# A change to a kernel

A Trainium2 kernel in raw Bass. Each change is traced through the code before it is run; then its result is given, and at the end why.

## The inputs

From the reference program:

~~~python
D_MODEL = 1024
BATCH = 1
SEQ = 512
DEPTH = 1
D_RNN = 1280
RNN_BLOCKS = 10
RNN_BW = D_RNN // RNN_BLOCKS
CONV_W = 4
LRU_C = 8.0
N_HEADS = 8
HEAD_DIM = 128
D_ATT = N_HEADS * HEAD_DIM
KV_RANK = 256
IDX_HEADS = 8
IDX_DIM = 64
TOPK_MAX = 256
Q_BLOCK = 128
IDX_SCALE = IDX_DIM ** -0.5 * IDX_HEADS ** -0.5
ATT_SCALE = HEAD_DIM ** -0.5
N_GROUPS = 4
EXP_PER_GROUP = 8
N_EXPERTS = N_GROUPS * EXP_PER_GROUP
TOP_K_INNER = 2
D_EXPERT = 512
MOE_BLOCK = 128
N_BRANCH = 2
EPS = 1e-6
SPLITS = (D_RNN, D_RNN, D_ATT, KV_RANK, IDX_HEADS * IDX_DIM, IDX_DIM, IDX_HEADS, N_BRANCH * D_MODEL)
D_IN = sum(SPLITS)
DEPTH_2 = 2
GRID_W = 64
NA_HEADS = 8
NA_HEAD_DIM = 64
NA_WIDTH = NA_HEADS * NA_HEAD_DIM
NA_WIN_ROWS = 8
NA_WIN_COLS = 16
NA_COL_BLOCK = NA_WIN_COLS
NA_KEY_COL_BLOCK = 2 * NA_WIN_COLS
DIFF_HEADS = 4
DIFF_HEAD_DIM = 64
DIFF_QK_WIDTH = DIFF_HEADS * 2 * DIFF_HEAD_DIM
DIFF_V_WIDTH = DIFF_HEADS * 2 * DIFF_HEAD_DIM
MLA_HEADS = 8
MLA_NOPE_DIM = 64
MLA_V_DIM = 64
def setup_inputs(seed=0):
    out = dict(first_inputs(seed))
    for name, value in second_inputs(seed + 1).items():
        if name != "x":
            out[name + "_2"] = value
    return out
def setup_inputs(seed=0):
    import zlib
    import numpy as np
    out = dict(_drawn_inputs(seed))
    spreads = {}
    factors = {'b_mod': 3.206,
     'norm1_g': 5.235,
     'conv_b': 6.79,
     'b_rg_a': 8.0,
     'b_rg_x': 8.0,
     'kv_norm_g': 8.0,
     'norm2_g': 7.306,
     'b_group': 7.373,
     'b_expert': 8.0,
     'final_g': 5.48,
     'b_gate_2': 8.0,
     'na_rpb_2': 8.0,
     'diff_lambda_2': 6.224,
     'diff_subln_g_2': 8.0,
     'mla_q_norm_g_2': 8.0,
     'mla_kv_norm_g_2': 8.0,
     'w_mla_qb_2': 5.013,
     'w_mla_kvb_2': 2.988}
    for name, (base, spread) in spreads.items():
        noise = np.random.default_rng([zlib.crc32(name.encode()), seed]).standard_normal(out[name].shape)
        drawn = base * np.exp(spread * noise) if base else spread * noise
        out[name] = __import__('jax').numpy.asarray(drawn.astype(out[name].dtype))
    for name, factor in factors.items():
        out[name] = (out[name] * factor).astype(out[name].dtype)
    return out
~~~

## The kernel

This version passes the check below. Parts that the changes do not touch are left out, as marked.

~~~python
from contextlib import ExitStack
import math
import numpy as np
import concourse.bass as bass
from concourse import mybir
P = 128
SEQ = 512
D = 1024
DC = D // P
NQB = SEQ // P
D_RNN = 1280
RC = D_RNN // P
CONV_W = 4
LRU_C = 8.0
HEADS = 8
KV_RANK = 256
KVC = KV_RANK // P
# ... lines 18 to 27 left out
LN_EPS = 1e-5
# ... lines 29 to 32 left out
LAYERS = 2
D_FF = 2816
FFC = D_FF // P
# ... lines 36 to 38 left out
DN_ALPHA = (2 * LAYERS) ** 0.25
ROPE_THETA = 500000.0
MQ_RANK = 384
MQC = MQ_RANK // P
MLA_QK = 96
NA_SCALE = 64 ** -0.5
DIFF_SCALE = 64 ** -0.5
MLA_SCALE = MLA_QK ** -0.5
NA_KEYS = [(0, 2), (0, 3), (1, 4), (2, 4)]
EARLY = 3
MIXED = ((("o", 0), ("g", 0)), (("o", 1), ("g", 1)), (("o", 2), ("o", 3)), (("o", 4), ("g", 2)), (("o", 5), ("o", 6)), (("o", 7),))
CHUNKS = 16
# ... lines 51 to 66 left out
def stream_plan():
    gates = [(f"{name}{m}", n * CHUNKS) for m in range(MG_SLOTS) for name, n in (("mg", 1), ("mod", MOD_SLOTS // MG_SLOTS))]
    first = [("xr", RC * DC), ("rg", 2 * RC), ("ckv", KVC * DC), ("qi", 4 * DC), ("ki", DC),
# ... lines 70 to 88 left out
    two, size = place(layer, 0)
# ... lines 90 to 110 left out
class Bank:
    def __init__(self, ps, banks, full, free):
        self.ps, self.banks, self.full, self.free = ps, banks, full, free
        self.made, self.took = 0, 0
    def claim(self, pe):
        if self.made >= 2:
            pe.wait_ge(self.free, self.made - 1)
        b = self.banks[self.made % 2]
        self.made += 1
        return self.ps[:, b, :]
    def take(self, eng):
        b = self.banks[self.took % 2]
        self.took += 1
        eng.wait_ge(self.full, self.took)
        return self.ps[:, b, :]
def build(nc, xT, crow, wmod, wfirst, wlayers, consts, vectors, brow, lamv, rpb, w13, w2, out):
    one, end1, two, size2 = stream_plan()
# ... lines 128 to 138 left out
    with ExitStack() as ctx:
        def at(name, kb, shape, dt=F32):
            return nc.alloc_sbuf_tensor_at(name, shape, dt, offset=(nc.sbuf_base + 31) // 32 * 32 + int(kb * 1024))
        def sem(name):
            return ctx.enter_context(nc.semaphore(name))
        hT = at("hT", 0, [P, DC, SEQ])
# ... lines 145 to 154 left out
        def V(name):
            a, b = vcol[name]
            return vec[:, a:b]
        ident, ones = K("ident"), K("ones")
# ... lines 159 to 170 left out
        n_var, n_rec, n_inv = sm(NQB), sm(NQB), sm(NQB)
# ... lines 172 to 188 left out
        acc = at("acc", 187, [P, SEQ])
# ... lines 190 to 247 left out
        x_hi = at("x_hi", 0, [P, DC, SEQ], F32R)
        x_lo = [at("xa_lo", 165, [P, DC, SEQ], F32R), at("xf_lo", 16, [P, DC, SEQ], F32R)]
        x_lo_f = [at("xa_lo_f", 165, [P, DC, SEQ]), uT]
# ... lines 251 to 261 left out
        ps = ctx.enter_context(nc.psum_tensor("ps", [P, 8, SEQ], F32))
        const_in, late_in, vec_in, x_in, c_in = (sem(n) for n in ("const_in", "late_in", "vec_in", "x_in", "c_in"))
        rest_in = sem("rest_in")
        x_back, a_lo_rdy = sem("x_back"), sem("a_lo_rdy")
        w_in = [sem(f"w_in{i}") for i in range(SLOTS)]
        w_used, hi_rdy, lo_rdy, t_rdy, y_hi_rdy, o2_rdy = (sem(n) for n in ("w_used", "hi_rdy", "lo_rdy", "t_rdy", "y_hi_rdy", "o2_rdy"))
        A = Bank(ps, (0, 1), sem("a_full"), sem("a_free"))
        B = Bank(ps, (2, 3), sem("b_full"), sem("b_free"))
        dve_step, pool_step = sem("dve_step"), sem("pool_step")
        c_silu, mod_used, pad_rdy = (sem(n) for n in ("c_silu", "mod_used", "pad_rdy"))
        mod_in = [sem(f"mod_in{q}") for q in range(4)]
        squared, sq_added, norm_var, norm_rstd, u_rdy = sem("squared"), sem("sq_added"), sem("norm_var"), sem("norm_rstd"), sem("u_rdy")
        inv_rdy = sem("inv_rdy")
# ... lines 275 to 289 stand in the diff
        part_in = [sem(f"part_in{k}") for k in range(12)]
        used13, used2 = [sem(f"used13_{a}") for a in range(2)], [sem(f"used2_{a}") for a in range(2)]
        sil_done, hid_done, ht_full, ht_done = (sem(n) for n in ("sil_done", "hid_done", "ht_full", "ht_done"))
        y_done, y_stored = [sem(f"y_done{a}") for a in range(2)], [sem(f"y_stored{a}") for a in range(2)]
# ... lines 294 to 309 stand in the diff
            cnt[key] += 1
            eng.wait_ge(s, cnt[key])
        def chunk(pe, c, n=1):
            slot = c // CHUNKS
            if slot != plan["at"]:
                assert not plan["owed"]
                passed = slot - plan["at"] - 1 if plan["at"] >= 0 else 0
                if passed:
                    plan["mod"] += passed
                    pe.wait_ge(mod_used, 1 + plan["mod"])
                plan["owed"] = 1 + passed if plan["at"] >= 0 else 0
                plan["at"] = slot
                q = split_no(slot)
                if q is None:
                    pe.wait_ge(w_in[slot % SLOTS], 16 * (slot // SLOTS + 1))
                else:
                    pe.wait_ge(lo_rdy, q + 1)
            return views(c, n)
        def views(c, n=1):
            slot, o = c // CHUNKS, (c % CHUNKS) * P
# ... lines 330 to 333 left out
        def said(ins):
            if plan["owed"]:
                ins.then_inc(w_used, 1)
                plan["owed"] -= 1
        def tile(pe, bank, c0, rhs, nk, m=P, wait=None):
# ... lines 339 to 346 left out
        def tile3(pe, bank, c0, hi, lo, nk, m=P, wait=None):
            for k in range(nk):
                wh, wl = chunk(pe, c0 + k)
                if wait is not None:
                    wait(k)
                said(pe.matmul(bank, wh[:, 0:m], hi[:, k, :], start=(k == 0), stop=False))
                pe.matmul(bank, wh[:, 0:m], lo[:, k, :], start=False, stop=False)
                ins = pe.matmul(bank, wl[:, 0:m], hi[:, k, :], start=False, stop=(k == nk - 1))
            return ins
# ... lines 356 to 376 left out
        def norm_pe(pe, n):
            squares_pe(pe, n)
            spread_pe(pe)
        def squares(act, X, n, wait=None):
            for c in range(n):
                if wait is not None:
                    wait(c)
                k = cnt["sq_a"]
                if k >= 2:
                    act.wait_ge(sq_added, k - 1)
                act.activation(sqb[:, k % 2, :], X[:, c, :], ACT.Square).then_inc(squared, 1)
                cnt["sq_a"] += 1
        def square_for_pe(act, x):
# ... lines 390 to 392 left out
            act.activation(sqb[:, k % 2, :], x, ACT.Square).then_inc(sq_made, 1)
            cnt["made"] += 1
        def weights_hi(act, c, ahead=2):
            slot = c // CHUNKS
            end = n_slots1 if slot < n_slots1 else n_slots1 + LAYERS * n_slots2
            upto = sum(g <= slot for g in split) + ahead
            while cnt["hi"] < min(upto, len(split)) and split[cnt["hi"]] < min(slot + SLOTS - 1, end):
                q, g = cnt["hi"], split[cnt["hi"]]
                act.wait_ge(w_in[g % SLOTS], 16 * (g // SLOTS + 1))
                if q >= HI_SLOTS:
                    act.wait_ge(w_used, split[q - HI_SLOTS] + 1)
                act.activation(w_hi[:, q % HI_SLOTS, :], wring[:, g % SLOTS, :], ACT.Copy).then_inc(hi_rdy, 1)
                cnt["hi"] += 1
        def weights_lo(pool, slot, pieces=1):
            q = split_no(slot)
            if q is not None:
                pool.wait_ge(hi_rdy, q + 1)
                n = CHUNKS * P // pieces
                for o in range(0, CHUNKS * P, n):
# ... lines 412 to 417 stand in the diff
                act.wait_ge(t_rdy, cnt["t_a"])
                act.activation(x_hi[:, c, :], x_lo_f[b[1]][:, c, :], ACT.Identity, bias=b[0][:, c:c + 1]).then_inc(y_hi_rdy, 1)
        def root(act):
            cnt["nv_a"] += 1
            act.wait_ge(norm_var, cnt["nv_a"])
            act.activation(n_inv, n_rec, ACT.Sqrt).then_inc(norm_rstd, 1)
        def sum_squares(dve, n):
            for c in range(n):
                sum_square(dve, c)
        def sum_square(dve, c):
                k = cnt["sq_d"]
# ... lines 429 to 441 left out
        def root_of_var(dve):
            dve.reciprocal(n_rec, n_var).then_inc(norm_var, 1)
            cnt["nv_d"] += 1
            dve.wait_ge(norm_rstd, cnt["nv_d"])
            after(dve, dve.tensor_tensor(n_var, n_var, n_inv, ALU.mult), dve_step, "dstep")
            after(dve, dve.tensor_tensor(n_var, n_var, n_inv, ALU.mult), dve_step, "dstep")
            after(dve, dve.tensor_scalar(n_var, n_var, -0.5, 1.5, ALU.mult, ALU.add), dve_step, "dstep")
            dve.tensor_tensor(n_inv, n_inv, n_var, ALU.mult).then_inc(inv_rdy, 1)
        def spread(dve):
            dve.tensor_copy(rstd, B.take(dve)).then_inc(B.free, 1)
            dve.wait_ge(B.free, B.took)
        def inverse_var(dve, width, eps):
            inverse_root(dve, width, eps)
            spread(dve)
        rstd = acc[:]
        def free_bank_b(dve):
            dve.engine_nop().then_inc(B.free, 1)
        def add_up(dve, X, c):
# ... lines 460 to 488 stand in the diff
                t = x_lo_f[to][:, c, :]
                dve.wait_ge(y_hi_rdy, cnt["t_d"] + c + 1)
                dve.scalar_tensor_tensor(out=x_lo[to][:, c, :], in0=t, scalar=b[:, c:c + 1], in1=x_hi[:, c, :].bitcast(F32),
                                         op0=ALU.add, op1=ALU.subtract).then_inc(rdy, 1)
            for c in range(DC):
                y = x_lo_f[to][:, c, :]
                dve.scalar_tensor_tensor(out=y, in0=X[:, c, :], scalar=g[:, c:c + 1], in1=scale, op0=ALU.mult, op1=ALU.mult).then_inc(t_rdy, 1)
                if c >= 1:
                    low(c - 1)
            low(DC - 1)
            cnt["t_d"] += DC
# ... lines 500 to 508 left out
        def woven(pe, c0, x, tiles, start, units):
            state = {}
            def fill(i):
# ... lines 512 to 517 left out
                for k in range(u * n, (u + 1) * n):
                    wh, wl = chunk(pe, c0 + t * DC + k)
# ... lines 520 to 525 left out
        def units_pe(pe, units, ready, Pb=Pb, fill=None):
# ... lines 527 to 555 left out
        def units_dve(dve, units, Pb=Pb, Lb=Lb, between=None):
# ... lines 557 to 564 left out
            def divide(h, q):
# ... lines 566 to 568 left out
                b, to = at_work["b"], o2[r:r + 64, h // 2, n]
# ... lines 570 to 603 left out
        def units_act(act, units, sums, Pb=Pb, PTs=(PT,), Lb=Lb, gates=None, between=None, pv_before=None):
# ... lines 605 to 641 left out
        def na_units():
            units, i0 = [], 0
            for h in range(HEADS):
# ... lines 645 to 651 left out
                def total(pe, h=h, r=r):
                    b = B.claim(pe)
                    x, width = PT2s[h % 2], max(hi - lo for lo, hi in NA_KEYS)
                    for j in range(width):
# ... lines 656 to 659 left out
                        for n in wide:
                            lo, hi = NA_KEYS[n]
# ... lines 662 to 688 left out
        for h in range(HEADS):
            for qb in range(NQB):
                dsa.append({"nk": qb + 1, "qb": qb, "h": h, "scale": DSA_SCALE, "summed": False,
                            "q": qT[:, h, qb * P:(qb + 1) * P], "k": kT[:, h, 0:(qb + 1) * P]})
                def bias(dve, h=h, qb=qb):
# ... lines 694 to 709 left out
        U_DSA = HEADS * NQB
        U_LAYER = 2 * HEADS * NQB
        def layer_pe(pe, l):
            base = {name: end1 + l * size2 + c for name, c in two.items()}
            xa, xf = (x_hi, x_lo[0]), (x_hi, x_lo[1])
            def out_tile(c0, branch, m):
# ... lines 716 to 738 stand in the diff
            assert B.made == B2 + l * B_LAYER, (B.made, B2)
            units_pe(pe, na_units(), lambda i: pe.wait_ge(A.free, A.made) if i == 0 else None, P2, woven(pe, base["na_g"], xa, DC, 3, 4))
            for m in range(DC):
                out_tile(base["na_o"] + 4 * m, 0, m)
            values(base["df_v"])
            def turn(perm, m, n=P):
# ... lines 745 to 747 left out
            for m in range(8):
                tile3(pe, A.claim(pe), base["df_qk"] + m * DC, *xa, DC).then_inc(A.full, 1)
# ... lines 750 to 752 left out
            pe.wait_ge(B.free, B.made)
            pe.wait_ge(roped, l * 16 + 8)
# ... lines 755 to 808 left out
            for h in range(0, HEADS, 2):
                tile(pe, A.claim(pe), base["kvb_k"] + (h // 2) * KVC, ckv2, KVC).then_inc(A.full, 1)
            for s_ in range(NQB):
                b = A.claim(pe)
                for k in range(KVC):
                    ins = pe.matmul(b, ckv2[:, k, s_ * P:(s_ + 1) * P], chunk(pe, base["kvb_v"] + 4 * k, 4), start=(k == 0), stop=(k == KVC - 1))
                    if k < KVC - 1:
                        said(ins)
                ins.then_inc(A.full, 1)
            pe.wait_ge(roped, l * 16 + 16)
            pe.wait_ge(keys_rdy, l + 1)
            assert B.made == B2 + l * B_LAYER + B_MLA, (B.made - B2, B_MLA)
            units_pe(pe, mla_units(), lambda i: pe.wait_ge(A.free, A.made) if i == 0 else None, P2,
                     woven(pe, base["ml_g"], xa, DC - EARLY, 7, 4))
            for m in range(DC):
                out_tile(base["ml_o"] + 4 * m, 2, m)
# ... lines 825 to 841 stand in the diff
            base = {name: end1 + l * size2 + c for name, c in two.items()}
            def gate(to, branch, m):
                act.activation(to, A.take(act), ACT.Tanh, scale=0.5, bias=half_b[l][:, branch * DC + m:branch * DC + m + 1]).then_inc(A.free, 1)
            def na_gates(i):
                if i >= 6 and i % 4 == 2:
                    gate(uT[:, (i - 6) // 4, :], 0, (i - 6) // 4)
            def na_weights(i):
                if i % 8 == 5:
                    weights_hi(act, base["na_g"] + (i // 8) * CHUNKS)
# ... lines 851 to 877 left out
            for i in range(U + 3):
                if i < U:
# ... lines 880 to 882 left out
                    for a in range(2):
                        act.wait_ge(pair_mx, 2 * k + a + 1)
                        act.activation(P2[:, 2 * (k % 2) + a, :], ps[:, pair_banks[k % 2][a], :], ACT.Exp,
                                       bias=negmax[:, 2 * (k % 2) + a:2 * (k % 2) + a + 1], scale=DIFF_SCALE,
# ... lines 887 to 924 left out
            for h in range(HEADS):
                if h >= 2:
                    act.wait_ge(roped, l * 16 + 8 + h - 1)
                copy(raw[0:MLA_QK, h % 2, :], MLA_QK)
            weights_hi(act, base["kvb_k"])
            act.wait_ge(merged_rdy, (3 * l + 2) * DC)
            for h in range(0, HEADS, 2):
                b = A.take(act)
# ... lines 933 to 935 left out
                copy(vM[:, s_, :])
            units_act(act, mla_units(), None, P2, (PT2,), gates=ml_gates, between=ml_weights, pv_before=B2 + l * B_LAYER + B_MLA)
            for m in (0, 4):
                weights_hi(act, base["ml_o"] + 4 * m)
            for m in range(DC):
                act.wait_ge(branches_in, l * DC + m + 1)
# ... lines 942 to 961 stand in the diff
            def merge(n, m):
                k = (3 * l + n) * DC + m
                g = (uT[:, m, :], df_gate[:, m, :], ml_gate[m])[n]
                STT(out=g, in0=g, scalar=1.0, in1=B.take(dve), op0=ALU.add, op1=ALU.mult).then_inc(B.free, 1)
                dve.wait_ge(B.free, B.took)
                if n == 0:
                    dve.engine_nop().then_inc(merged_rdy, 1)
                elif n == 1:
                    TT(uT[:, m, :], uT[:, m, :], g, ALU.add).then_inc(merged_rdy, 1)
                else:
                    if m == 0:
                        dve.wait_ge(merged_rdy, k)
                    TT(uT[:, m, :], uT[:, m, :], g, ALU.add).then_inc(branches_in, 1)
                    if m >= 1:
                        merged_low(m - 1)
            def merged_low(m):
                dve.wait_ge(m_hi_rdy, l * DC + m + 1)
                STT(out=m_lo[:, m, :], in0=uT[:, m, :], scalar=0.5, in1=m_hi[:, m, :].bitcast(F32), op0=ALU.mult, op1=ALU.subtract).then_inc(merged_rdy, 1)
# ... lines 980 to 1030 left out
            for n, parts in enumerate(MIXED):
# ... lines 1032 to 1037 left out
                elif n in (2, 4):
                    X, c_n, g = ((cq, MQC, V(f"mq_g{l}")), (ckv2, KVC, V(f"mkv_g{l}")))[n // 4]
                    spread(dve)
                    for c in range(c_n):
                        STT(out=X[:, c, :], in0=X[:, c, :], scalar=g[:, c:c + 1], in1=rstd, op0=ALU.mult, op1=ALU.mult).then_inc(lat_rdy, 1)
            x = krT[64:MLA_QK, :]
            t = raw[64:MLA_QK, 0, :]
            TT(t, B.take(dve)[64:MLA_QK, :], K("sin_m")[64:MLA_QK, :], ALU.mult).then_inc(B.free, 1)
            step(TT(x, x, K("cos_m")[64:MLA_QK, :], ALU.mult))
            dve.wait_ge(B.free, B.took)
            TT(x, x, t, ALU.add).then_inc(kr_rdy, 1)
            dve.wait_ge(kr_rdy, l + 1)
            dve.tensor_copy(k96[64:MLA_QK, :, :], krT[64:MLA_QK, :].unsqueeze(1).broadcast_to((32, HEADS, SEQ))).then_inc(keys_rdy, 1)
            for h in range(HEADS):
                dve.wait_ge(A.free, a + h + 1)
                rope(raw[0:MLA_QK, h % 2, :], q96[0:MLA_QK, h, :], K("cos_m")[0:MLA_QK, :], K("sin_m")[0:MLA_QK, :], MLA_QK).then_inc(roped, 1)
            a += HEADS + HEADS // 2 + NQB
            units_dve(dve, mla_units(), P2)
            a += DC - EARLY
            heads_split()
            dve.wait_ge(A.free, a)
# ... lines 1059 to 1074 stand in the diff
                dve.wait_ge(B.free, B.took)
                step(dve.tensor_copy(g_hi[:, m, :], g_f[:, m, :]))
# ... lines 1077 to 1093 stand in the diff
        def _(sp):
            for q in range(4):
                if q == 1:
                    sp.dma_start(vec[:], vectors).then_inc(vec_in, 16)
                    sp.dma_start(cs[:, 0:late[0]], consts[:, 0:late[0]]).then_inc(const_in, 16)
                if q == 2:
                    sp.dma_start(hT[:], xT).then_inc(x_in, 16)
                sp.dma_start(wmodS[:, 4 * q:4 * q + 4, :], wmod[:, 4 * q:4 * q + 4, :]).then_inc(mod_in[q], 16)
            for s in range(n_slots1):
                if s == SLOTS:
                    sp.dma_start(cs[:, late[1]:], consts[:, late[1]:]).then_inc(rest_in, 16)
                if s >= SLOTS:
                    sp.wait_ge(w_used, s - SLOTS + 1)
                if s == one["out"] // CHUNKS + 1:
                    sp.dma_start(xS[:], xT).then_inc(x_back, 16)
                sp.dma_start(wring[:, s % SLOTS, :], wfirst[s]).then_inc(w_in[s % SLOTS], 16)
# ... lines 1110 to 1131 left out
            sp.dma_start(cs[:, late[0]:late[1]], consts[:, late[0]:late[1]]).then_inc(late_in, 16)
            sp.wait_ge(route_rdy, 1)
            over = sp.value_load(overI[0:1, 0:1], min_val=0, max_val=1)
            with sp.If(over):
# ... lines 1136 to 1141 left out
                sp.wait_ge(used2[1], 2 * MOE_ALL)
            sp.wait_ge(used2[1], 2 * MOE_PAIRS)
            for r in range(NQB):
                sp.wait_ge(rows_back[r], 32)
            for l in range(LAYERS):
                for s in range(n_slots2):
                    g = n_slots1 + l * n_slots2 + s
# ... lines 1149 to 1155 stand in the diff
        def _(pool):
            pool.dma_start(csil, crow.partition_broadcast(P)).then_inc(c_in, 16)
            pool.wait_ge(mod_used, 1)
            pool.memset(xr[:, :, 0:CONV_W - 1], 0.0).then_inc(pad_rdy, 1)
            pool.memset(zeros[:], 0).then_inc(pool_step, 1)
            pool.wait_ge(pool_step, 1)
            pool.dma_start(table.rearrange("(p b) o -> p (b o)", p=P), zeros[:]).then_inc(table_clear, 16)
            pool.dma_start(browS, brow).then_inc(brow_in, 16)
            def better_root(n):
                step = lambda ins: after(pool, ins, pool_fix, "pfix")
# ... lines 1166 to 1213 left out
            for l in range(LAYERS):
                def table_in(h):
                    k = l * HEADS + h
                    if h >= 2:
                        pool.wait_ge(near_rdy, k - 1)
                    pool.dma_start(rp[:, h % 2, :], rpb[l, h]).then_inc(rp_in, 16)
                def near_bias(h):
                    k = l * HEADS + h
                    pool.wait_ge(rp_in, 16 * (k + 1))
                    if h + 1 < HEADS:
                        table_in(h + 1)
                    if h >= 2:
                        pool.wait_ge(mx_rdy, U_DSA + l * U_LAYER + 4 * (h - 1))
                    m = K("na_mask").rearrange("p (t c) -> p t c", c=16)
                    i0 = 0
                    for n, (lo, hi) in enumerate(NA_KEYS):
                        w = hi - lo
                        ins = pool.tensor_tensor(
                            near[:, h % 2, i0 * P:(i0 + w) * P].rearrange("p (t r c) -> p t r c", r=GRID_ROWS, c=16),
                            rp[:, h % 2, (lo - n + 1) * P:(hi - n + 1) * P].rearrange("p (t r c) -> p t r c", r=GRID_ROWS, c=16),
# ... lines 1234 to 1242 stand in the diff
                    if slot in (4, 5):
                        near_bias(slot - 4)
                    for h in {attention + 3: (2, 3), attention + 4: (4, 5, 6), attention + 5: (7,)}.get(slot, ()):
                        near_bias(h)
                    weights_lo(pool, n_slots1 + l * n_slots2 + slot, 4 if slot in beside_pairs else 1)
        @block.scalar
        def _(act):
# ... lines 1250 to 1252 left out
            act.activation(s_abs, V("lam"), ACT.Abs).then_inc(sp_rdy, 1)
# ... lines 1254 to 1258 left out
            for n in range(RC):
                weights_hi(act, one["xr"] + n * DC)
                act.activation(xr[:, n, CONV_W - 1:CONV_W - 1 + SEQ], A.take(act), ACT.Copy).then_inc(A.free, 1)
# ... lines 1262 to 1302 left out
            for m in range(2 * DC):
                weights_hi(act, one[f"mg{m // 2}"] + (m % 2) * DC)
                to = mixT if m < DC else gb
# ... lines 1306 to 1401 left out
        def _(dve):
# ... lines 1403 to 1443 left out
            after(dve, dve.tensor_scalar(hsp, hsp, LRU_C, None, ALU.mult), dve_step, "dstep")
# ... lines 1445 to 1448 left out
                after(dve, dve.tensor_scalar(rnn[:, n, :], xr[:, n, 0:SEQ], cw[:, n:n + 1], cb[:, n:n + 1], ALU.mult, ALU.add), dve_step, "dstep")
# ... lines 1450 to 1459 left out
                after(dve, dve.tensor_scalar(t[:, 1, :], t[:, 1, :], 0.5, 0.5, ALU.mult, ALU.add), dve_step, "dstep")
# ... lines 1461 to 1521 left out
            c0 = K("causal")
            after(dve, dve.tensor_scalar(sel[:, 0, :], c0, MASKED / OUT_OF_SIGHT, None, ALU.mult), dve_step, "dstep")
# ... lines 1524 to 1553 left out
                after(dve, dve.tensor_tensor(mixT[:, m, :], mixT[:, m, :], gb[:, m, :], ALU.add), dve_step, "dstep")
                after(dve, dve.tensor_copy(mix_hi[:, m, :], mixT[:, m, :]), dve_step, "dstep")
# ... lines 1556 to 1567 left out
                    after(dve, dve.tensor_tensor(both[:], ident[:, 0:GROUPS + EXPERTS], ident[:, 64:64 + GROUPS + EXPERTS], ALU.add), dve_step, "dstep")
# ... lines 1569 to 1573 left out
            TT, TS, STT = dve.tensor_tensor, dve.tensor_scalar, dve.scalar_tensor_tensor
# ... lines 1575 to 1670 left out
            dve.tensor_copy(bexpI[:], T("be")).then_inc(route_rdy, 1)
# ... lines 1672 to 1765 left out
        def _(pe):
# ... lines 1767 to 1835 left out
            for m in range(DC):
                tile3(pe, B.claim(pe), one["att_out"] + m * DC, a_hi, a_lo, DC,
                      wait=(lambda k: pe.wait_ge(a_lo_rdy, k + 1)) if m == 0 else None).then_inc(B.full, 1)
            for m in range(DC):
                tile3(pe, B.claim(pe), one["out"] + m * DC, mix_hi, mix_lo, DC,
                      wait=(lambda k: pe.wait_ge(mix2_rdy, k + 1)) if m == 0 else None).then_inc(B.full, 1)
# ... lines 1842 to 1958 left out
def _chunks(w, nk=None):
    k, m = w.shape
    return w.reshape(k // P, P, m // P, P).transpose(2, 0, 1, 3).reshape(-1, P, P)
# ... lines 1962 to 2007 left out
    for n_, (lo, hi) in enumerate(NA_KEYS):
# ... lines 2009 to 2019 left out
def _arrays(i):
    one, end1, two, size2 = stream_plan()
# ... lines 2022 to 2024 left out
    parts = {n: _chunks(part[n]) for n in ("xr", "gr", "q", "ckv", "qi", "mg")}
# ... lines 2026 to 2040 left out
    first = _stream(one, end1, parts)
    layers = []
    for l in range(LAYERS):
# ... lines 2044 to 2046 left out
        parts = {n: _chunks(part[n]) for n in ("na_qk", "df_qk", "cq", "mckv")}
        parts["na_v"], parts["df_v"] = _blocks(part["na_v"]), _blocks(part["df_v"])
        parts["kr"] = _chunks(_wide(np.concatenate([part["mckv"][:, 192:], part["kr"]], 1)))
        for b, name in enumerate(("na", "df", "ml")):
            parts[name + "_g"] = _chunks(part["gate"][:, b * D:(b + 1) * D])
            parts[name + "_o"] = _chunks(i["w_branch_2"][l, b])
# ... lines 2053 to 2056 left out
        for m in range(EARLY):
            parts[f"ml_g{m}"] = ml_g[m * DC:(m + 1) * DC]
        qb = i["w_mla_qb_2"][l].reshape(MQ_RANK, HEADS, MLA_QK)
        parts["qb"] = np.concatenate([_chunks(_wide(qb[:, h])) for h in range(HEADS)])
        kvb = i["w_mla_kvb_2"][l].reshape(256, HEADS, 2, 64)
        parts["kvb_k"] = _chunks(kvb[:, :, 0].reshape(256, 512))
# ... lines 2063 to 2069 stand in the diff
    names = {"b_mod": "b_mod", "norm1_g": "norm1_g", "conv_w": "conv_w", "conv_b": "conv_b", "b_rg_a": "b_rg_a",
             "b_rg_x": "b_rg_x", "lam": "lru_lambda", "kv_g": "kv_norm_g", "norm2_g": "norm2_g", "final_g": "final_g",
             "ln_in_g": "ln_in_g_2", "ln_in_b": "ln_in_b_2"}
    per = {"b_gate": "b_gate_2", "subln": "diff_subln_g_2", "mq_g": "mla_q_norm_g_2", "mkv_g": "mla_kv_norm_g_2",
           "ln1_g": "ln1_g_2", "ln1_b": "ln1_b_2", "ln2_g": "ln2_g_2", "ln2_b": "ln2_b_2"}
    vectors = np.zeros((P, n), np.float32)
    for name, (a, b) in vcol.items():
        v = i[names[name]] if name in names else i[per[name[:-1]]][int(name[-1])]
        vectors[:, a:b] = _columns(np.asarray(v).reshape(-1))
    rpb = np.zeros((LAYERS, HEADS, P, 3, GRID_ROWS, 16), np.float32)
# ... lines 2080 to 2111 left out
~~~

## The check

Each version is built for the chip and then run in the instruction-level simulator with its race detector on. The run must end, and the outputs must be finite and agree with the reference within bounds. A version can fail by a data race, a semaphore race, a deadlock, NaN or inf, wrong values, a read of memory that it has not written, or a refusal by the build. The simulator fills memory that was never written with NaN and refuses most reads of bytes that still belong to an earlier tile.

## Change 1, to the kernel above

~~~diff
--- before.py
+++ after.py
@@ -275,15 +275,15 @@
         a_coef, sp_rdy = sem("a_coef"), sem("sp_rdy")
         conv_rdy, gate_s, gate_t, gated_x, decay_rdy = (sem(n) for n in ("conv_rdy", "gate_s", "gate_t", "gated_x", "decay_rdy"))
         root_sq, half_inv, root_fixed, pool_fix = (sem(n) for n in ("root_sq", "half_inv", "root_fixed", "pool_fix"))
-        lru_sqrt, h_rdy, gelu_rdy, gh_rdy = (sem(n) for n in ("lru_sqrt", "h_rdy", "gelu_rdy", "gh_rdy"))
-        ckv_raw, qik_rdy, wi_rdy, ckv_rdy = (sem(n) for n in ("ckv_raw", "qik_rdy", "wi_rdy", "ckv_rdy"))
-        g_rdy, q_rdy, k_rdy, v_rdy, mix2_rdy = (sem(n) for n in ("g_rdy", "q_rdy", "k_rdy", "v_rdy", "mix2_rdy"))
-        ix_score, ix_rel, ix_acc, sel_rdy = (sem(n) for n in ("ix_score", "ix_rel", "ix_acc", "sel_rdy"))
-        sc_rdy, mx_rdy, exp_done, p_norm, turned, pt_rdy, att_rdy = (
-            sem(n) for n in ("sc_rdy", "mx_rdy", "exp_done", "p_norm", "turned", "pt_rdy", "att_rdy"))
+        lru_sqrt, h_rdy, gh_rdy = (sem(n) for n in ("lru_sqrt", "h_rdy", "gh_rdy"))
+        ckv_rdy = sem("ckv_rdy")
+        mix2_rdy = sem("mix2_rdy")
+        ix_score, ix_rel, ix_acc = (sem(n) for n in ("ix_score", "ix_rel", "ix_acc"))
+        sc_rdy, mx_rdy, exp_done, p_norm, turned, pt_rdy = (
+            sem(n) for n in ("sc_rdy", "mx_rdy", "exp_done", "p_norm", "turned", "pt_rdy"))
         h1_rdy = sem("h1_rdy")
-        table_clear, brow_in, u_stored, logit_in, ohot, gl_diff, gl_exp, e_diff, e_exp, route_rdy = (sem(n) for n in (
-            "table_clear", "brow_in", "u_stored", "logit_in", "ohot", "gl_diff", "gl_exp", "e_diff", "e_exp", "route_rdy"))
+        table_clear, brow_in, u_stored, ohot, gl_diff, gl_exp, e_diff, e_exp, route_rdy = (sem(n) for n in (
+            "table_clear", "brow_in", "u_stored", "ohot", "gl_diff", "gl_exp", "e_diff", "e_exp", "route_rdy"))
         tix_rdy, table_set, ids_in = (sem(n) for n in ("tix_rdy", "table_set", "ids_in"))
         shift_sum, shift_kept, picked, ids0_full, ids0_rdy = (sem(n) for n in ("shift_sum", "shift_kept", "picked", "ids0_full", "ids0_rdy"))
         xs_in, xt_full, xt_done = sem("xs_in"), sem("xt_full"), sem("xt_done")
@@ -294,16 +294,18 @@
         rows_back = [sem(f"rows_back{r}") for r in range(NQB)]
         mixed_rows, h2_rdy, b1_rdy, summed, centered, x_rdy = (sem(n) for n in (
             "mixed_rows", "h2_rdy", "b1_rdy", "summed", "centered", "x_rdy"))
-        lam_in, lam_sum, lam_exp, sub_rdy = (sem(n) for n in ("lam_in", "lam_sum", "lam_exp", "sub_rdy"))
-        rp_in, near_rdy, roped, vals_rdy, keys_rdy = (sem(n) for n in ("rp_in", "near_rdy", "roped", "vals_rdy", "keys_rdy"))
+        lam_in, lam_sum, lam_exp = (sem(n) for n in ("lam_in", "lam_sum", "lam_exp"))
+        rp_in, near_rdy, roped, keys_rdy = (sem(n) for n in ("rp_in", "near_rdy", "roped", "keys_rdy"))
         pair_exp, pair_norm, pair_turned, pair_pt = (sem(n) for n in ("pair_exp", "pair_norm", "pair_turned", "pair_pt"))
         sq_made, sq_summed, in_tiles = (sem(n) for n in ("sq_made", "sq_summed", "in_tiles"))
-        pair_sc, pair_mx, o_rdy, gated_rdy, merged_rdy = (sem(n) for n in ("pair_sc", "pair_mx", "o_rdy", "gated_rdy", "merged_rdy"))
+        pair_sc, pair_mx, o_rdy, merged_rdy = (sem(n) for n in ("pair_sc", "pair_mx", "o_rdy", "merged_rdy"))
+        dev_rdy, dev_sq, dev_sq_in, norm_sums, norm_products, out_rdy = (sem(n) for n in (
+            "dev_rdy", "dev_sq", "dev_sq_in", "norm_sums", "norm_products", "out_rdy"))
         branches_in, m_hi_rdy = sem("branches_in"), sem("m_hi_rdy")
         lat_rdy, kr_rdy, hid_rdy = (sem(n) for n in ("lat_rdy", "kr_rdy", "hid_rdy"))
         stored = sem("stored")
         n_norm = {"act": 0, "dve": 0, "pe": 0, "i": 0}
-        cnt = {"made": 0, "summed_p": 0, "sums": 0, "hi": 0, "t_a": 0, "t_d": 0, "sq_a": 0, "sq_d": 0, "sq_p": 0, "nv_a": 0, "nv_d": 0, "nv_p": 0, "dv": 0, "av": 0, "pv": 0, "scaled": 0}
+        cnt = {"ln_p": 0, "ln_d": 0, "ln_a": 0, "made": 0, "summed_p": 0, "sums": 0, "hi": 0, "t_a": 0, "t_d": 0, "sq_a": 0, "sq_d": 0, "sq_p": 0, "nv_a": 0, "nv_d": 0, "nv_p": 0, "dv": 0, "av": 0, "pv": 0, "scaled": 0}
         plan = {"at": -1, "owed": 0, "mod": 0}
         def after(eng, ins, s, key):
             ins.then_inc(s, 1)
@@ -412,6 +414,20 @@
                     ins = pool.tensor_tensor(w_lo[:, slot % SLOTS, o:o + n], wring[:, slot % SLOTS, o:o + n],
                                              w_hi[:, q % HI_SLOTS, o:o + n].bitcast(F32), ALU.subtract)
                 ins.then_inc(lo_rdy, 1)
+        def norm_in_step_act(act, where, c0, nk):
+            events = [(c, 0, c) for c in range(-(c0 % CHUNKS), nk * DC, CHUNKS)]
+            events += [(nk * (max(c, 2) + 1) + (2 if c > 2 else 1), 1, c) for c in range(DC)]
+            i = cnt["ln_a"]
+            for _, kind, c in sorted(events):
+                if kind == 0:
+                    weights_hi(act, c0 + max(c, 0))
+                else:
+                    act.wait_ge(dev_rdy, DC * i + c + 1)
+                    if DC * i + c >= 2:
+                        act.wait_ge(dev_sq_in, DC * i + c - 1)
+                    act.activation(x_lo_f[where][:, 3 + c % 2, :], hT[:, c, :], ACT.Square).then_inc(dev_sq, 1)
+            cnt["ln_a"] += 1
+            root(act)
         def norm_hi(act, b):
             for c in range(DC):
                 cnt["t_a"] += 1
@@ -460,29 +476,98 @@
             dve.tensor_tensor(acc[:], X[:, 0, :] if c == 1 else acc[:], X[:, c, :], ALU.add).then_inc(summed, 1)
             cnt["sum"] = cnt.get("sum", 0) + 1
             dve.wait_ge(summed, cnt["sum"])
-        def center(dve, X):
-            b = B.take(dve)
-            dve.tensor_scalar(acc[:], b, 1.0 / D, None, ALU.mult).then_inc(B.free, 1)
-            dve.wait_ge(B.free, B.took)
-            for c in range(DC):
-                dve.tensor_tensor(X[:, c, :], X[:, c, :], acc[:], ALU.subtract).then_inc(centered, 1)
-            cnt["cen"] = cnt.get("cen", 0) + DC
-            dve.wait_ge(centered, cnt["cen"])
+        def shift_pe(pe, where):
+            pe.wait_ge(norm_sums, 2 * cnt["ln_p"] + 1)
+            pe.matmul(ps[:, 4, :], ones, x_lo_f[where][:, 0, :], start=True, stop=True).then_inc(norm_products, 1)
+        def norm_in_step_pe(pe, where):
+            cnt["ln_p"] += 1
+            i = cnt["ln_p"]
+            dev, sq = x_lo_f[where][:, 1, :], x_lo_f[where][:, 2, :]
+            pe.wait_ge(norm_sums, 2 * i)
+            for r in range(NQB):
+                ins = pe.matmul(ps[:, 5, r:r + 1], dev[:, r * P:(r + 1) * P], ones[:, 0:1], start=True, stop=True)
+            ins.then_inc(norm_products, 1)
+            pe.wait_ge(dev_sq_in, DC * i)
+            for r in range(NQB):
+                ins = pe.matmul(ps[:, 5, NQB + r:NQB + r + 1], sq[:, r * P:(r + 1) * P], ones[:, 0:1], start=True, stop=True)
+            ins.then_inc(norm_products, 1)
+            pe.matmul(ps[:, 6, :], ones, dev, start=True, stop=True).then_inc(norm_products, 1)
+            cnt["nv_p"] += 1
+            pe.wait_ge(inv_rdy, cnt["nv_p"])
+            for r in range(NQB):
+                ins = pe.matmul(ps[:, 7, r * P:(r + 1) * P], n_inv[:, r:r + 1].broadcast_to((P, P)), ident, start=True, stop=True)
+            ins.then_inc(norm_products, 1)
         def mean_pe(pe):
             cnt["sum_p"] = cnt.get("sum_p", 0) + DC - 1
             pe.wait_ge(summed, cnt["sum_p"])
             pe.matmul(B.claim(pe), ones, acc[:], start=True, stop=True).then_inc(B.full, 1)
-        def normed(dve, X, Y, g, b):
-            sum_squares(dve, DC)
-            inverse_var(dve, D, LN_EPS)
+        def norm_in_step(dve, where, to, g, b):
+            i = cnt["ln_d"]
+            cnt["ln_d"] += 1
+            X, T = x_lo[where], x_lo_f[where]
+            shift, dev, sq = (T[:, n, :] for n in range(3))
+            TT, TS, STT = dve.tensor_tensor, dve.tensor_scalar, dve.scalar_tensor_tensor
+            def mark(ins):
+                ins.then_inc(dve_step, 1)
+                cnt["dstep"] += 1
+                return cnt["dstep"]
+            def step(ins):
+                dve.wait_ge(dve_step, mark(ins))
+            def square_in(c):
+                dve.wait_ge(dev_sq, DC * i + c + 1)
+                x = T[:, 3 + c % 2, :]
+                ins = dve.tensor_copy(sq, x) if c == 0 else TT(sq, sq, x, ALU.add)
+                ins.then_inc(dev_sq_in, 1)
+                dve.wait_ge(dev_sq_in, DC * i + c + 1)
             for c in range(DC):
-                after(dve, dve.scalar_tensor_tensor(out=X[:, c, :], in0=X[:, c, :], scalar=g[:, c:c + 1], in1=rstd,
-                                                    op0=ALU.mult, op1=ALU.mult), dve_step, "dstep")
-                dve.tensor_scalar(Y[:, c, :], X[:, c, :], b[:, c:c + 1], None, ALU.add).then_inc(x_rdy, 1)
-        def normed_split(dve, X, to, g, b):
-            sum_squares(dve, DC)
-            inverse_var(dve, D, LN_EPS)
-            scale_split(dve, X, to, g, b, x_rdy)
+                n = mark(TT(hT[:, c, :], x_hi[:, c, :].bitcast(F32), X[:, c, :].bitcast(F32), ALU.add))
+            dve.wait_ge(dve_step, n)
+            for m in range(3):
+                STT(out=hT[:, m, :], in0=hT[:, m, :], scalar=DN_ALPHA, in1=B.take(dve), op0=ALU.mult, op1=ALU.add).then_inc(B.free, 1)
+                dve.wait_ge(B.free, B.took)
+                if m == 1:
+                    TT(shift, hT[:, 0, :], hT[:, 1, :], ALU.add).then_inc(norm_sums, 1)
+            dve.wait_ge(norm_products, 5 * i + 1)
+            step(TS(shift, ps[:, 4, :], 1.0 / (2 * P), None, ALU.mult))
+            for c in range(3):
+                TT(hT[:, c, :], hT[:, c, :], shift, ALU.subtract).then_inc(dev_rdy, 1)
+            for c in range(3, DC):
+                n = mark(STT(out=hT[:, c, :], in0=hT[:, c, :], scalar=DN_ALPHA, in1=shift, op0=ALU.mult, op1=ALU.subtract))
+            dve.wait_ge(dev_rdy, DC * i + 3)
+            step(TT(dev, hT[:, 0, :], hT[:, 1, :], ALU.add))
+            step(TT(dev, dev, hT[:, 2, :], ALU.add))
+            dve.wait_ge(dve_step, n)
+            square_in(0)
+            square_in(1)
+            for m in range(3, DC):
+                square_in(m - 1)
+                TT(hT[:, m, :], B.take(dve), hT[:, m, :], ALU.add).then_inc(dev_rdy, 1)
+                free_bank_b(dve)
+                dve.wait_ge(dev_rdy, DC * i + m + 1)
+                ins = TT(dev, dev, hT[:, m, :], ALU.add)
+                if m < DC - 1:
+                    step(ins)
+            ins.then_inc(norm_sums, 1)
+            square_in(DC - 1)
+            dve.wait_ge(norm_products, 5 * i + 2)
+            step(TS(n_rec, ps[:, 5, 0:NQB], 1.0 / D, None, ALU.mult))
+            step(STT(out=n_inv, in0=n_rec, scalar=-1.0, in1=n_rec, op0=ALU.mult, op1=ALU.mult))
+            dve.wait_ge(norm_products, 5 * i + 3)
+            step(TS(n_var, ps[:, 5, NQB:2 * NQB], 1.0 / D, LN_EPS, ALU.mult, ALU.add))
+            step(TT(n_var, n_var, n_inv, ALU.add))
+            root_of_var(dve)
+            dve.wait_ge(norm_products, 5 * i + 4)
+            def center(c):
+                return mark(STT(out=hT[:, c, :], in0=ps[:, 6, :], scalar=-1.0 / D, in1=hT[:, c, :], op0=ALU.mult, op1=ALU.add))
+            ready = [center(0)]
+            dve.wait_ge(norm_products, 5 * i + 5)
+            for c in range(DC):
+                if c + 1 < DC:
+                    ready.append(center(c + 1))
+                dve.wait_ge(dve_step, ready[c])
+                y = hT[:, c, :] if to is None else x_lo_f[to][:, c, :]
+                STT(out=y, in0=hT[:, c, :], scalar=g[:, c:c + 1], in1=ps[:, 7, :], op0=ALU.mult, op1=ALU.mult).then_inc(t_rdy, 1)
+            cnt["t_d"] += DC
         def scale_split(dve, X, to, g, b, rdy, scale=None):
             scale = rstd if scale is None else scale
             def low(c):
@@ -716,23 +801,25 @@
                 tile3(pe, B.claim(pe), c0, o_hi, o_lo, 4,
                       wait=(lambda k: pe.wait_ge(o2_rdy, 4 * (3 * l + branch) + k + 1)) if m == 0 else None).then_inc(B.full, 1)
             def values(c0, wait=None):
-                for j in range(NQB):
-                    b = A.claim(pe)
+                for group in ((0, 1), (2,), (3,)):
+                    b = {j: A.claim(pe) for j in group}
                     for k in range(DC):
                         c = c0 + 4 * k
-                        if k < DC // 2 or j == NQB - 1:
+                        if k < DC // 2 or group[-1] == NQB - 1:
                             wh, wl = chunk(pe, c, 4)
                         else:
-                            if j == 0 and k == DC // 2:
+                            if group[0] == 0 and k == DC // 2:
                                 pe.wait_ge(lo_rdy, split_no(c // CHUNKS) + 1)
                             wh, wl = views(c, 4)
-                        if j == 0 and wait is not None:
+                        if group[0] == 0 and wait is not None:
                             wait(k)
-                        xh, xl = (x[:, k, j * P:(j + 1) * P] for x in xa)
-                        said(pe.matmul(b, xh, wh, start=(k == 0), stop=False))
-                        pe.matmul(b, xh, wl, start=False, stop=False)
-                        ins = pe.matmul(b, xl, wh, start=False, stop=(k == DC - 1))
-                    ins.then_inc(A.full, 1)
+                        for j in group:
+                            xh, xl = (x[:, k, j * P:(j + 1) * P] for x in xa)
+                            said(pe.matmul(b[j], xh, wh, start=(k == 0), stop=False))
+                            pe.matmul(b[j], xh, wl, start=False, stop=False)
+                            ins = pe.matmul(b[j], xl, wh, start=False, stop=(k == DC - 1))
+                            if k == DC - 1:
+                                ins.then_inc(A.full, 1)
             values(base["na_v"], lambda k: pe.wait_ge(x_rdy, 2 * DC * l + k + 1))
             for m in range(8):
                 tile3(pe, A.claim(pe), base["na_qk"] + m * DC, *xa, DC).then_inc(A.full, 1)
@@ -825,17 +912,28 @@
             for m in range(DC):
                 tile3(pe, B.claim(pe), base["out2"] + m * DC, m_hi, m_lo, DC,
                       wait=(lambda k: pe.wait_ge(merged_rdy, (3 * l + 2) * DC + k + 1)) if m == 0 else None).then_inc(B.full, 1)
-            mean_pe(pe)
-            norm_pe(pe, DC)
-            for m in range(FFC):
-                tile3(pe, A.claim(pe), base["ffn_in"] + 2 * m * DC, *xf, DC,
-                     wait=(lambda k: pe.wait_ge(x_rdy, 2 * DC * l + DC + k + 1)) if m == 0 else None).then_inc(A.full, 1)
+                if m == 2:
+                    shift_pe(pe, 0)
+            norm_in_step_pe(pe, 0)
+            first = A.claim(pe), B.claim(pe)
+            for k in range(DC):
+                pe.wait_ge(x_rdy, 2 * DC * l + DC + k + 1)
+                for n, b in enumerate(first):
+                    wh, wl = chunk(pe, base["ffn_in"] + 2 * k + n)
+                    said(pe.matmul(b, wh, xf[0][:, k, :], start=(k == 0), stop=False))
+                    pe.matmul(b, wh, xf[1][:, k, :], start=False, stop=False)
+                    ins = pe.matmul(b, wl, xf[0][:, k, :], start=False, stop=(k == DC - 1))
+                    if k == DC - 1:
+                        ins.then_inc((A, B)[n].full, 1)
+            for m in range(1, FFC):
+                tile3(pe, A.claim(pe), base["ffn_in"] + 2 * m * DC, *xf, DC).then_inc(A.full, 1)
                 tile3(pe, B.claim(pe), base["ffn_in"] + (2 * m + 1) * DC, *xf, DC).then_inc(B.full, 1)
             for m in range(DC):
                 tile3(pe, B.claim(pe), base["ffn_out"] + m * FFC, g_hi, g_lo, FFC,
-                     wait=(lambda k: pe.wait_ge(hid_rdy, l * FFC + k + 1)) if m == 0 else None).then_inc(B.full, 1)
-            mean_pe(pe)
-            norm_pe(pe, DC)
+                      wait=(lambda k: pe.wait_ge(hid_rdy, l * FFC + k + 1)) if m == 0 else None).then_inc(B.full, 1)
+                if m == 2:
+                    shift_pe(pe, 1)
+            norm_in_step_pe(pe, 1)
         def layer_act(act, l):
             def copy(to, n=P):
                 act.activation(to, A.take(act)[0:n, :], ACT.Copy).then_inc(A.free, 1)
@@ -942,20 +1040,18 @@
                 act.activation(m_hi[:, m, :], uT[:, m, :], ACT.Copy, scale=0.5).then_inc(m_hi_rdy, 1)
                 if m == DC // 2 - 1:
                     weights_hi(act, base["out2"])
-            for m in range(DC):
-                weights_hi(act, base["out2"] + m * DC)
-            squares(act, hT, DC, lambda c: act.wait_ge(centered, DC + 2 * DC * l + c + 1))
-            root(act)
+            norm_in_step_act(act, 0, base["out2"], DC)
             norm_hi(act, (V(f"ln1_b{l}"), 1))
             for m in range(FFC):
-                weights_hi(act, end1 + l * size2 + two["ffn_in"] + 2 * m * DC)
+                weights_hi(act, base["ffn_in"] + 2 * m * DC)
                 act.activation(g_f[:, m, :], A.take(act), ACT.Silu).then_inc(A.free, 1)
-            for c in [*range(0, DC * FFC, CHUNKS), DC * FFC - 1]:
-                weights_hi(act, base["ffn_out"] + c)
-            squares(act, hT, DC, lambda c: act.wait_ge(centered, 2 * DC + 2 * DC * l + c + 1))
-            root(act)
+            norm_in_step_act(act, 1, base["ffn_out"], FFC)
             if l < LAYERS - 1:
                 norm_hi(act, (V(f"ln2_b{l}"), 0))
+            else:
+                for c in range(DC):
+                    act.wait_ge(t_rdy, cnt["t_a"] + c + 1)
+                    act.activation(hT[:, c, :], hT[:, c, :], ACT.Identity, bias=V(f"ln2_b{l}")[:, c:c + 1]).then_inc(out_rdy, 1)
         def layer_dve(dve, l):
             step = lambda ins: after(dve, ins, dve_step, "dstep")
             TT, TS, STT = dve.tensor_tensor, dve.tensor_scalar, dve.scalar_tensor_tensor
@@ -1059,16 +1155,7 @@
             for m in range(DC):
                 merge(2, m)
             merged_low(DC - 1)
-            def residual(where):
-                for m in range(DC):
-                    STT(out=hT[:, m, :], in0=x_hi[:, m, :].bitcast(F32), scalar=DN_ALPHA, in1=B.take(dve), op0=ALU.mult, op1=ALU.add).then_inc(B.free, 1)
-                    dve.wait_ge(B.free, B.took)
-                    step(STT(out=hT[:, m, :], in0=x_lo[where][:, m, :].bitcast(F32), scalar=DN_ALPHA, in1=hT[:, m, :], op0=ALU.mult, op1=ALU.add))
-                    if m >= 1:
-                        add_up(dve, hT, m)
-            residual(0)
-            center(dve, hT)
-            normed_split(dve, hT, 1, V(f"ln1_g{l}"), V(f"ln1_b{l}"))
+            norm_in_step(dve, 0, 1, V(f"ln1_g{l}"), V(f"ln1_b{l}"))
             for m in range(FFC):
                 dve.wait_ge(A.free, a + m + 1)
                 TT(g_f[:, m, :], B.take(dve), g_f[:, m, :], ALU.mult).then_inc(B.free, 1)
@@ -1077,17 +1164,12 @@
                 TT(g_lo[:, m, :], g_f[:, m, :], g_hi[:, m, :].bitcast(F32), ALU.subtract).then_inc(hid_rdy, 1)
             a += FFC
             assert a == A2 + (l + 1) * A_LAYER, (a, A2, A_LAYER)
-            residual(1)
-            center(dve, hT)
-            if l < LAYERS - 1:
-                normed_split(dve, hT, 0, V(f"ln2_g{l}"), V(f"ln2_b{l}"))
-            else:
-                normed(dve, hT, hT, V(f"ln2_g{l}"), V(f"ln2_b{l}"))
+            norm_in_step(dve, 1, 0 if l < LAYERS - 1 else None, V(f"ln2_g{l}"), V(f"ln2_b{l}"))
         A2 = RC + 2 * RC + KVC + 4 + 1 + 1 + RC + 2 * DC + HEADS + HEADS + 2 * NQB + HEADS + 1 + 2 * NQB
         A_LAYER = 4 + 8 + DC + 4 + 8 + 4 + DC + MQC + KVC + 1 + HEADS + HEADS // 2 + NQB + DC + FFC
         B2 = 2 + DC + 2 + DC + DC + 1 + 1 + 1 + DC + 1 + 1
         B_MLA = HEADS + DC + 8 + 2 * 4 + DC + 2 * 2 + 1 + HEADS
-        B_LAYER = B_MLA + HEADS + DC + DC + 3 + FFC + DC + 3
+        B_LAYER = B_MLA + HEADS + DC + DC + FFC + DC
         cnt["rp"] = 0
         block = ctx.enter_context(nc.Block())
         @block.sync
@@ -1149,7 +1231,7 @@
                     sp.wait_ge(w_used, g - SLOTS + 1)
                     sp.dma_start(wring[:, g % SLOTS, :], wlayers[l, s]).then_inc(w_in[g % SLOTS], 16)
             for c in range(DC):
-                sp.wait_ge(x_rdy, 2 * DC * LAYERS + c + 1)
+                sp.wait_ge(out_rdy, c + 1)
                 sp.dma_start(out[:, c, :], hT[:, c, :]).then_inc(stored, 16)
             sp.wait_ge(stored, 16 * DC)
         @block.gpsimd
@@ -1234,9 +1316,19 @@
                             m[:, i0:i0 + w, :].unsqueeze(2).broadcast_to((P, w, GRID_ROWS, 16)), ALU.add)
                         i0 += w
                     ins.then_inc(near_rdy, 1)
+                def norm_lo(to, b):
+                    for c in range(DC):
+                        cnt["lo_p"] = cnt.get("lo_p", DC * 2) + 1
+                        pool.wait_ge(y_hi_rdy, cnt["lo_p"])
+                        pool.scalar_tensor_tensor(out=x_lo[to][:, c, :], in0=x_lo_f[to][:, c, :], scalar=b[:, c:c + 1],
+                                                  in1=x_hi[:, c, :].bitcast(F32), op0=ALU.add, op1=ALU.subtract).then_inc(x_rdy, 1)
                 attention = two["na_g"] // CHUNKS
                 beside_pairs = range(two["df_g"] // CHUNKS + 2, two["cq"] // CHUNKS + 2)
                 for slot in range(n_slots2):
+                    if slot == 2 and l > 0:
+                        norm_lo(0, V(f"ln2_b{l - 1}"))
+                    if slot == two["ffn_in"] // CHUNKS + 3:
+                        norm_lo(1, V(f"ln1_b{l}"))
                     if slot == 3:
                         pool.wait_ge(x_rdy, DC + 2 * DC * l)
                         table_in(0)
@@ -2063,7 +2155,8 @@
         parts["kvb_v"] = _blocks(kvb[:, :, 1].reshape(256, 512))
         parts["out2"] = _chunks(i["w_out_2"][l])
         gu = i["w_ffn_in_2"][l].reshape(D, 2, FFC, P).transpose(0, 2, 1, 3).reshape(D, 2 * D_FF)
-        parts["ffn_in"] = _chunks(gu)
+        gu = _chunks(gu)
+        parts["ffn_in"] = np.concatenate([gu[:2 * DC].reshape(2, DC, P, P).transpose(1, 0, 2, 3).reshape(-1, P, P), gu[2 * DC:]])
         parts["ffn_out"] = _chunks(i["w_ffn_out_2"][l])
         layers.append(_stream(two, size2, parts))
     vcol, n = vector_plan()
~~~

### Trace

1. The hunks in order.
 - Semaphores: unused names dropped; `dev_rdy`, `dev_sq`, `dev_sq_in`, `norm_sums`, `norm_products`, `out_rdy` and counters `ln_p/ln_d/ln_a` added.
 - `norm_in_step_act` on ScalarE: weight splits mixed with squares of `hT` into `x_lo_f[where][:, 3..4]`.
 - `shift_pe`, `norm_in_step_pe`, `norm_in_step`: scratch rows 0 to 4 of `x_lo_f[where]`, PSUM banks 4 to 7, `n_rec/n_var/n_inv`.
 - `values`: row blocks grouped (0,1),(2),(3) on bank pair A.
 - `layer_pe`: `shift_pe` after m == 2, first FFN tiles of A and B interleaved.
 - `layer_act`, `layer_dve`: new calls; last-layer bias on ScalarE with `out_rdy`.
 - `B_LAYER` loses 3 twice; sync waits on `out_rdy`.
 - Pool: `norm_lo` writes `x_lo[to]` and increments `x_rdy`.
 - Host: first 16 `ffn_in` chunks reordered.

2. Host order. `gu[:2*DC]` becomes (2, 8), transposed to (8, 2), so chunk 2k+n holds half n, block k. The PE reads `base["ffn_in"] + 2 * k + n`: k=0 gives 0,1; k=4 gives 8,9; k=7 gives 14,15. The remaining chunks start at 16, where m=1 reads. These agree.

3. `values`. Group (0,1) claims both A banks, and each is filled at k=7 with its own `A.full` increment, j=0 then j=1. The slot advances only in the group ending in 3, since the others use `views` for k≥4 behind the `lo_rdy` wait at k=4. The next claim waits for the older bank's free. Closed.

4. Bank B counts. Each norm formerly claimed one mean and two further B banks; now it claims none, and 8+22+8 remain. In `norm_in_step`, m=0..2 increment `B.free` on the STT, and m=3..7 through `free_bank_b`, an engine nop after the TT. That gives 8 takes and 8 frees. `B_LAYER` loses 3+3. Closed.

5. Could `x_rdy` starve? Before layer 0 the stream wait expects 8. `norm_lo(1)` brings it to 16 and `norm_lo(0)` at slot 2 of layer 1 to 24, which slot 3 waits for (8 + 16·1). `lo_p` begins at 16, so its waits run 17..24, 25..32, 33..40, following `norm_hi`. The number of `y_hi_rdy` increments before the layers stands in left-out lines. The `ffn_in` alignment and `HI_SLOTS`, which decide whether Pool reaches `norm_lo` after slot +2, are also left out; nothing printed shows a cycle there.

6. ScalarE order for nk=8. Squares c=0..2 sit at 25, c=3 at 34, c=4 at 42, c=5 at 50, c=6 at 58, c=7 at 66. Can DVE and ScalarE block each other? Square c=2 waits `dev_sq_in` 1, posted by `square_in(0)`, which needs square 0 only. At m=3 DVE runs `square_in(2)` before `dev_rdy` 4, and square 3 waits `dev_rdy` 4 and `dev_sq_in` 2. At m=7 `square_in(6)` needs square 6, whose `dev_rdy` 7 came at m=6. For nk=22 the positions are 67, 90, 112 up to 178; tile 7 claims its bank after tile 5 is freed, for which `square_in(4)` at 112 suffices. No cycle appears.

7. SBUF scratch. `hT` and `x_hi` both lie at offset 0, so `hT = x_hi + x_lo` is in place, element for element. The wait on `dve_step` n covers the reads of X before `shift` overwrites row 0. Later `y` goes into the other `x_lo_f`, or into `hT` in the last layer. ScalarE writes `x_hi[c]` only after `t_rdy` for c, when DVE has finished reading `hT[c]`. Pool reads `x_hi`, `x_lo_f` and the bias after `y_hi_rdy`, behind ScalarE, which read the same bias. Its operands are all SBUF, which Pool may access. The output path waits `out_rdy` for each c.

8. `n_inv` is used for the negative squared mean, then by ScalarE's root, then by the PE. The chain is step, `norm_var`, `norm_rstd`, `inv_rdy`, and DVE finally waits `norm_products` 5. Closed by those waits.

9. PSUM. Bank 4 receives one product and increments `norm_products` to 1; DVE waits for 1 before reading. Bank 6 is read after 4 and bank 7 after 5, with no further PE write to either in that pass.

10. Bank 5 carries two groups. PE: four matmuls into `ps[:, 5, r:r + 1]`, r=0..3, then `norm_products` 2; then `pe.wait_ge(dev_sq_in, DC * i)`; then four into columns 4..7, then 3. Here `cnt["ln_p"]` has already been incremented, so in the first pass the wait is for `dev_sq_in` 8.

11. DVE, same pass, i=0: `square_in(7)` raises `dev_sq_in` to 8 and waits for it. Then it waits `norm_products` 2 and executes `TS(n_rec, ps[:, 5, 0:NQB], ...)`. Is that read placed before the PE's second group? The PE's release is `dev_sq_in` 8, posted before the read. Is it placed after it? That would take a wait for 3, but the wait is for 2; the wait for 3 follows two more vector steps. No other semaphore joins them. `norm_sums` 2 precedes both.

12. Timing is close as well. The first group needs only `norm_sums` 2, while `dev_sq_in` 8 still needs the last square and add. When it arrives, PE writes `ps[:, 5, 4:8]` while DVE starts reading `ps[:, 5, 0:4]`. Do disjoint columns save it? Each matmul has 128 stationary columns, so output covers partitions 0..127, all four quadrants, and the read covers them too. The Trainium skill's page on PSUM says that a TensorE write and a VectorE read in one bank and quadrant collide even at disjoint columns, and that the hardware does not stall. The finding stands.

13. Second and later passes repeat it: i=1 waits `norm_products` 7 against a PE write released by `dev_sq_in` 16. The read of columns 4..7 waits 3 and is ordered; only the first read is exposed.

14. Weighing: counts, weight order, scratch reuse and bank claims agree where printed. The certain flaw is the unordered pair on bank 5, present in the first layer's first norm. The forecast is a PSUM bank conflict, reported as a data race; the left-out slot constants leave a smaller chance of a hang.

Verdict before the run: it fails with a data race (chance of passing: 20 in 100).

### Result

The version was refused by the build.

~~~text
ValueError: I-1586: Engine Pool is invalid for TensorScalarPtr instruction. Must be DVE. A scalar_tensor_tensor runs only on the Vector engine (DVE), and the compiler refuses the program. Use nc.vector.scalar_tensor_tensor
  line 2201, in kernel: build(nc, **args)
  line 1237, in build: @block.gpsimd
  line 1331, in _: norm_lo(1, V(f"ln1_b{l}"))
  line 1323, in norm_lo: pool.scalar_tensor_tensor(out=x_lo[to][:, c, :], in0=x_lo_f[to][:, c, :], scalar=b[:, c:c + 1],
~~~

## Trying a fix

The message refuses a TensorScalarPtr on engine Pool: the `pool.scalar_tensor_tensor` at line 1323, in `norm_lo`, called at line 1331 as `norm_lo(1, V(f"ln1_b{l}"))`. Change 1 set this off by moving the low half from DVE's `scale_split` to Pool; step 7 checked only memory access. The repair can keep `norm_lo` on Pool and form (x_lo_f + b) - x_hi with a permitted opcode. `near_bias` already uses `tensor_tensor` with a broadcast operand there, so two of them suffice, with a semaphore between. That avoids `tensor_scalar` with a pointer scalar, which may meet the same refusal. No other printed Pool line has this slip. Separately, steps 10 to 12 hold: bank 5 is read after 5i+2 while PE may write its second group; waiting for 5i+3 orders it.

~~~diff
--- before.py
+++ after.py
@@ -305,4 +305,5 @@
         lat_rdy, kr_rdy, hid_rdy = (sem(n) for n in ("lat_rdy", "kr_rdy", "hid_rdy"))
         stored = sem("stored")
+        lo_biased = sem("lo_biased")
         n_norm = {"act": 0, "dve": 0, "pe": 0, "i": 0}
         cnt = {"ln_p": 0, "ln_d": 0, "ln_a": 0, "made": 0, "summed_p": 0, "sums": 0, "hi": 0, "t_a": 0, "t_d": 0, "sq_a": 0, "sq_d": 0, "sq_p": 0, "nv_a": 0, "nv_d": 0, "nv_p": 0, "dv": 0, "av": 0, "pv": 0, "scaled": 0}
@@ -550,5 +551,5 @@
             ins.then_inc(norm_sums, 1)
             square_in(DC - 1)
-            dve.wait_ge(norm_products, 5 * i + 2)
+            dve.wait_ge(norm_products, 5 * i + 3)
             step(TS(n_rec, ps[:, 5, 0:NQB], 1.0 / D, None, ALU.mult))
             step(STT(out=n_inv, in0=n_rec, scalar=-1.0, in1=n_rec, op0=ALU.mult, op1=ALU.mult))
@@ -1321,6 +1322,8 @@
                         cnt["lo_p"] = cnt.get("lo_p", DC * 2) + 1
                         pool.wait_ge(y_hi_rdy, cnt["lo_p"])
-                        pool.scalar_tensor_tensor(out=x_lo[to][:, c, :], in0=x_lo_f[to][:, c, :], scalar=b[:, c:c + 1],
-                                                  in1=x_hi[:, c, :].bitcast(F32), op0=ALU.add, op1=ALU.subtract).then_inc(x_rdy, 1)
+                        y = x_lo_f[to][:, c, :]
+                        pool.tensor_tensor(y, y, b[:, c:c + 1].broadcast_to((P, SEQ)), ALU.add).then_inc(lo_biased, 1)
+                        pool.wait_ge(lo_biased, cnt["lo_p"] - DC * 2)
+                        pool.tensor_tensor(x_lo[to][:, c, :], y, x_hi[:, c, :].bitcast(F32), ALU.subtract).then_inc(x_rdy, 1)
                 attention = two["na_g"] // CHUNKS
                 beside_pairs = range(two["df_g"] // CHUNKS + 2, two["cq"] // CHUNKS + 2)
~~~

Both Pool instructions are plain `tensor_tensor`, and `lo_biased` counts 1 to 24 over three calls, ordering the in-place sum before the subtraction. ScalarE has read the row before `y_hi_rdy`, so overwriting it is safe. The 5i+3 wait closes no cycle: `dev_sq_in` 8(i+1) is already posted. One more semaphore is offset by the dropped names. The remaining risk is a second fault behind the refusal: the start of `lo_p` at 16, or the unseen slot constants. Chance of passing: 69 in 100.

The patched version passed the check.

The run confirms that the build accepts the two Pool `tensor_tensor` steps. It does not test the bank 5 wait alone, and nothing was run on a chip. The patch cures the refusal and gives up the fused instruction and the overlap of DVE's mean steps with PE's second group. Returning the low half to DVE was another place. "step 7 checked only memory access" is false: it also checked order, "behind ScalarE".

## Why change 1 failed

The deciding rule is the build's own: this fused form belongs to DVE, wherever its operands lie and however its waits stand. Before the change, `low` inside `scale_split` issued the same arithmetic on DVE, where the build accepts it.

On a chip. The build refuses this version, so no program exists and nothing reaches a chip.

The trace in hindsight. Step 7 went wrong. It passed the Pool instruction with "Its operands are all SBUF, which Pool may access". That tests memory reach and assumes that the engine has the instruction. In the printed code every other `scalar_tensor_tensor` is on DVE, and Pool's printed arithmetic is `pool.tensor_tensor` only. That contrast marked `norm_lo` as the one new pairing of engine and instruction, though the refusal itself rests on the builder's rule.

Steps 10 to 12 named a second fault, the read of `ps[:, 5, 0:NQB]` beside the PE's second group in bank 5. The recount holds: DVE waits for 5i+2, while that group is released by `dev_sq_in` 8(i+1). By the Trainium skill's PSUM page the finding is likely right, but no run showed it, since the refusal came first and the patched version waits for 5i+3. Step 14 ranked it first and named no refusal, so its forecast of a data race was wrong: a refusal by the build precedes any run. The positions in step 6 and the waits in step 5 recount correctly.

To carry over. When a change moves arithmetic to another engine, check that this engine has that very instruction before checking operands, counts and order. `scalar_tensor_tensor` is refused on Pool even with all operands in SBUF.
